# A change to a kernel

A Trainium2 kernel in Tile. Each change is traced through the code before it is run; then its result is given, and at the end why.

## The inputs

From the reference program:

~~~python
D_MODEL = 1024
BATCH = 1
SEQ = 512
DEPTH = 1
GRID_W = 64
CTX_LEN = 256
EPS = 1e-6
ROPE_THETA = 10000.0
V_HEAD_DIM = 128
QK_NOPE_DIM = 128
QK_ROPE_DIM = 64
Q_LORA_RANK = 256
KV_LORA_RANK = 256
MLA_HEADS = D_MODEL // (2 * V_HEAD_DIM)
MLA_WIDTH = MLA_HEADS * V_HEAD_DIM
QK_HEAD_DIM = QK_NOPE_DIM + QK_ROPE_DIM
Q_BLOCK = 128
HGRN_KEY_DIM = 128
HGRN_VAL_DIM = 128
HGRN_HEADS = D_MODEL // (2 * HGRN_VAL_DIM)
HGRN_WIDTH = HGRN_HEADS * HGRN_KEY_DIM
CHUNK = 64
MIX_WIDTH = MLA_WIDTH + HGRN_HEADS * HGRN_VAL_DIM
IN_SIZES = (Q_LORA_RANK, KV_LORA_RANK, QK_ROPE_DIM,
            HGRN_WIDTH, HGRN_WIDTH, HGRN_WIDTH, HGRN_WIDTH, HGRN_WIDTH)
IN_COLS = sum(IN_SIZES)
D_FF = -(-8 * D_MODEL // (3 * 256)) * 256
kernel_name = "hymba_mla_hgrn2_dit_block"
_drawn_inputs = setup_inputs
def setup_inputs(seed: int = 0) -> dict:
    key = jax.random.key(seed)
    ks = jax.random.split(key, 24)
    def nrm(k, shape, scale):
        return jax.random.normal(k, shape, jnp.float32) * scale
    def gain(k, shape):
        return 1.0 + nrm(k, shape, 0.05)
    return {
        "x": nrm(ks[0], (BATCH, SEQ, D_MODEL), 1.0),
        "c": nrm(ks[1], (BATCH, D_MODEL), 1.0),
        "ctx": nrm(ks[2], (BATCH, CTX_LEN, D_MODEL), 1.0),
        "c_ctx": nrm(ks[3], (D_MODEL,), 1.0),
        "w_mod": nrm(ks[4], (DEPTH, D_MODEL, 6 * D_MODEL), 0.5 * D_MODEL ** -0.5),
        "b_mod": nrm(ks[5], (DEPTH, 6 * D_MODEL), 0.02),
        "g_norm_mix": gain(ks[6], (DEPTH, D_MODEL)),
        "g_norm_ffn": gain(ks[7], (DEPTH, D_MODEL)),
        "w_in": nrm(ks[8], (DEPTH, D_MODEL, IN_COLS), D_MODEL ** -0.5),
        "g_q_norm": gain(ks[9], (DEPTH, Q_LORA_RANK)),
        "w_uq": nrm(ks[10], (DEPTH, Q_LORA_RANK, MLA_HEADS * QK_HEAD_DIM), Q_LORA_RANK ** -0.5),
        "g_kv_norm": gain(ks[11], (DEPTH, KV_LORA_RANK)),
        "w_ukv": nrm(ks[12], (DEPTH, KV_LORA_RANK, MLA_HEADS * (QK_NOPE_DIM + V_HEAD_DIM)), KV_LORA_RANK ** -0.5),
        "lb_fwd": nrm(ks[13], (DEPTH + 1, HGRN_WIDTH), 0.1),
        "lb_bwd": nrm(ks[14], (DEPTH + 1, HGRN_WIDTH), 0.1),
        "g_hgrn_norm": gain(ks[15], (DEPTH, HGRN_VAL_DIM)),
        "w_out": nrm(ks[16], (DEPTH, MIX_WIDTH, D_MODEL), MIX_WIDTH ** -0.5),
        "w_gate": nrm(ks[17], (DEPTH, D_MODEL, D_FF), D_MODEL ** -0.5),
        "w_up": nrm(ks[18], (DEPTH, D_MODEL, D_FF), D_MODEL ** -0.5),
        "w_down": nrm(ks[19], (DEPTH, D_FF, D_MODEL), D_FF ** -0.5),
        "g_final": gain(ks[20], (D_MODEL,)),
    }
def setup_inputs(seed=0):
    import zlib
    import numpy as np
    out = dict(_drawn_inputs(seed))
    spreads = {}
    factors = {'ctx': 5.502,
     'c_ctx': 2.919,
     'g_norm_mix': 3.839,
     'g_norm_ffn': 3.576,
     'g_q_norm': 8.0,
     'w_uq': 3.214,
     'g_kv_norm': 8.0,
     'lb_fwd': 7.306,
     'lb_bwd': 7.534,
     'g_hgrn_norm': 7.772}
    for name, (base, spread) in spreads.items():
        noise = np.random.default_rng([zlib.crc32(name.encode()), seed]).standard_normal(out[name].shape)
        drawn = base * np.exp(spread * noise) if base else spread * noise
        out[name] = __import__('jax').numpy.asarray(drawn.astype(out[name].dtype))
    for name, factor in factors.items():
        out[name] = (out[name] * factor).astype(out[name].dtype)
    return out
~~~

## The kernel

This version passes the check below. Parts that the changes do not touch are left out, as marked.

~~~python
import math
from contextlib import ExitStack
import numpy as np
import concourse.bass as bass
import concourse.tile as tile
from concourse import mybir
from concourse._compat import with_exitstack
F32 = mybir.dt.float32
F32R = mybir.dt.float32r
I32 = mybir.dt.int32
BF16 = mybir.dt.bfloat16
AF = mybir.ActivationFunctionType
ALU = mybir.AluOpType
AX = mybir.AxisListType
P = 128
DM = 1024
KT = DM // P
NL = 512
NC = 256
NT = NL + NC
NH = 4
CH = 64
NCH = NL // CH
DFF = 2816
FT = DFF // P
EPS = 1e-6
SCALE = 1.0 / math.sqrt(192.0)
UNIT = 1024
NW_IN = 25
VC = {}
# ... lines 31 to 35 left out
NVEC = _off
CC = {}
_off = 0
for _n, _w in (("ident", 128), ("sel", 2), ("cos", 512), ("sin", 512)):
    CC[_n] = (_off, _off + _w)
    _off += _w
NCST = _off
@with_exitstack
def block_kernel(ctx: ExitStack, tc: tile.TileContext, xT, ctxT, vec, cin, cst, msk, wm, wmt, wi, wqkv, wo, wgu, wd, out):
    nc = tc.nc
    def pool(name, side, bufs=1):
        return tc.alloc_tile_pool(name=name, bufs=bufs, side=side, reuse_waits="tile")
    psum = ctx.enter_context(tc.tile_pool(name="psum", bufs=4, space=bass.MemoryType.PSUM))
    uid = [0]
    def nm(s):
        uid[0] += 1
        return f"{s}_{uid[0]}"
    def big():
        return psum.tile([P, 2, 512], F32, tag="big", name=nm("big"), bufs=2)
    def sm():
        return psum.tile([P, 512], F32, tag="sm", name=nm("sm"), bufs=4)
    class prio:
        def __init__(self, n):
            self.n = n
        def __enter__(self):
            self.p = tc.cur_priority
            tc.cur_priority = max(0, self.p - self.n)
        def __exit__(self, *a):
            tc.cur_priority = max(self.p, tc.cur_priority + self.n)
    L0 = pool("L0", "left")
    cs = L0.tile([P, NCST], F32, name="cs")
    vc = L0.tile([P, NVEC], F32, name="vc")
    ones = L0.tile([P, P], F32, name="ones")
    epst = L0.tile([P, 1], F32, name="epst")
    nc.sync.dma_start(vc, vec)
    nc.vector.memset(ones, 1.0)
    nc.vector.memset(epst, EPS)
    epst2 = L0.tile([P, 1], F32, name="epst2")
    def V(name):
        a, b = VC[name]
        return vc[:, a:b]
    def C(name):
        a, b = CC[name]
        return cs[:, a:b]
    ident = C("ident")
    units = []
    for u in range(NW_IN):
        units.append(("wi", wi[u], UNIT))
    for u in range(4):
        units.append(("wqkv", wqkv[u], UNIT) if u != 1 else ("wqkv", wqkv[u][:, : UNIT // 2], UNIT // 2))
    for u in range(8):
        units.append(("wo", wo[u], UNIT))
    for u in range(2 * FT):
        units.append(("wgu", wgu[u], UNIT))
    for n in range(KT):
        for part in range(3):
            w = UNIT if part < 2 else DFF - 2 * UNIT
            units.append(("wd", wd[n][:, part * UNIT : part * UNIT + w], w))
    made = []
    stage = {"pool": L0, "f": 3, "s": 3}
    def make_unit(i):
        kind, src, w = units[i]
        f = L0.tile([P, UNIT], F32, tag="wf", name=nm("wf"), bufs=3)
        nc.sync.dma_start(f[:, :w], src)
        if kind == "wo" and i >= WO0 + 4:
            hi = stage["pool"].tile([P, UNIT], F32R, tag="rh", name=nm("rh"), bufs=4)
            lo = stage["pool"].tile([P, UNIT], F32R, tag="rl", name=nm("rl"), bufs=4)
        elif i == GU0 + 3:
            hi = N2.tile([P, UNIT], F32R, tag="xh", name=nm("xh"), bufs=1)
            lo = N2.tile([P, UNIT], F32R, tag="xl", name=nm("xl"), bufs=1)
        else:
            hi = L0.tile([P, UNIT], F32R, tag="wh", name=nm("wh"), bufs=3)
            lo = L0.tile([P, UNIT], F32R, tag="wl", name=nm("wl"), bufs=3)
        nc.scalar.copy(hi[:, :w], f[:, :w])
        nc.vector.tensor_sub(lo[:, :w], f[:, :w], hi[:, :w].bitcast(F32))
        made.append((hi, lo))
    WO0 = NW_IN + 4
    GU0 = WO0 + 8
    WD0 = GU0 + 2 * FT
    def prefetch(n):
        while len(made) < min(n, len(units)):
            make_unit(len(made))
    def unit(i, ahead=2):
        prefetch(i + 1 + ahead)
        return made[i]
    def mm3(o, L, R, start, stop):
        (lh, ll), (rh, rl) = L, R
        nc.tensor.matmul(o, lh, rh, start=start, stop=False, skip_group_check=True)
        nc.tensor.matmul(o, lh, rl, start=False, stop=False, skip_group_check=True)
        nc.tensor.matmul(o, ll, rh, start=False, stop=stop, skip_group_check=True)
    def sl(t, f):
        return f(t[0]), f(t[1])
    side = []
    def tick(n=1):
        for _ in range(n):
            for g in list(side[:3]):
                if next(g, 1):
                    side.remove(g)
    def drain():
        while side:
            tick()
    def rstd_sums(sqs, ntok):
        nb = ntok // P
        pss = sm()
        for b in range(nb):
            for j, s in enumerate(sqs):
                nc.tensor.matmul(pss[:, 2 * b : 2 * b + 2], s[:, b * P : (b + 1) * P], ones[:, 0:2],
                                 start=(j == 0), stop=(j == len(sqs) - 1), skip_group_check=True)
        return pss[:, 0 : 2 * nb : 2], nb
    def newton(r, t, v, n):
        for _ in range(n):
            nc.vector.tensor_mul(t, r, r)
            nc.vector.scalar_tensor_tensor(t, t, -0.5, v, op0=ALU.mult, op1=ALU.mult)
            nc.vector.scalar_tensor_tensor(r, t, 1.5, r, op0=ALU.add, op1=ALU.mult)
    def rstd_cols(tp, sums, dim, fast=False):
        src, n = sums
        v = tp.tile([P, 8], F32, tag="rs_v", name=nm("rsv"), bufs=2)[:, :n]
        t = tp.tile([P, 8], F32, tag="rs_t", name=nm("rst"), bufs=2)[:, :n]
        r = tp.tile([P, 8], F32, tag="rs_r", name=nm("rsr"), bufs=2)[:, :n]
        if fast:
            nc.scalar.activation(r, src, AF.Sqrt, bias=epst, scale=1.0 / dim)
            nc.vector.tensor_scalar(v, src, 1.0 / dim, EPS, op0=ALU.mult, op1=ALU.add)
            nc.vector.reciprocal(r, r)
            newton(r, t, v, 1)
        else:
            i = tp.tile([P, 8], I32, tag="rs_i", name=nm("rsi"), bufs=2)[:, :n]
            nc.vector.tensor_scalar(v, src, 1.0 / dim, EPS, op0=ALU.mult, op1=ALU.add)
            nc.vector.tensor_scalar(i, v.bitcast(I32), 1, None, op0=ALU.arith_shift_right)
            nc.vector.tensor_scalar(r.bitcast(I32), i, -1.0, float(0x5F3759DF), op0=ALU.mult, op1=ALU.add)
            newton(r, t, v, 3)
        return r, n
    def rstd_diag(tp, cols):
        r, nb = cols
        dg = tp.tile([P, 4, P], F32, tag="rs_d", name=nm("rsd"), bufs=1)
        for b in range(nb):
            if b % 2:
                nc.scalar.activation(dg[:, b, :], ident, AF.Copy, scale=r[:, b : b + 1])
            else:
                nc.vector.tensor_scalar(dg[:, b, :], ident, r[:, b : b + 1], None, op0=ALU.mult)
        return dg, nb
    def rstd_spread(diag):
        dg, nb = diag
        pb = sm()
        for b in range(nb):
            nc.tensor.matmul(pb[:, b * P : (b + 1) * P], ones, dg[:, b, :], start=True, stop=True,
                             skip_group_check=True)
        return pb
    def rstd_bcast(tp, sqs, ntok, dim, fast=False):
        return rstd_spread(rstd_diag(tp, rstd_cols(tp, rstd_sums(sqs, ntok), dim, fast)))
    D = pool("D", "right")
    E = pool("E", "right")
    sp256 = E.tile([P, 3, NC], F32, tag="kr", name="sp256", bufs=1)
    spk = E.tile([P, NT], F32, tag="kl", name="spk", bufs=1)
    n256 = [0]
    n512 = [0]
    def temp(n):
        if n == NL:
            n512[0] += 1
            if n512[0] % 3 == 0:
                return spk[:, :NL]
            return A.tile([P, n], F32, tag="t512", name=nm("t512"), bufs=2)
        n256[0] += 1
        return sp256[:, n256[0] % 3, :]
    wsp = []
    for p, tag, n in ((E, "eb", 3), (E, "ea", 2), (D, "da", 2), (D, "db", 2), (D, "dc", 2)):
        t = p.tile([P, n, UNIT], F32, tag=tag, name=nm("wms"), bufs=1)
        wsp += [t[:, i, :] for i in range(n)]
    B = pool("B", "right")
    hh = B.tile([P, KT, NL], F32R, name="hh")
    hl = B.tile([P, KT, NL], F32R, name="hl")
    gh = B.tile([P, KT, NC], F32R, name="gh")
    gl = B.tile([P, KT, NC], F32R, name="gl")
    A = pool("A", "right")
    xs = A.tile([P, KT, NL], F32, name="xs")
    xc = A.tile([P, KT, NC], F32, name="xc")
    csil = A.tile([P, KT, 32], F32, name="csil")
    nc.gpsimd.memset(csil, 0.0)
    ce = A.tile([P, 16], F32, name="ce")
# ... lines 214 to 217 left out
    def load_wm(n):
        while len(wms) < n:
            u = len(wms)
            f = wsp[u] if u < len(wsp) else A.tile([P, UNIT], F32, tag="wm", name=nm("wm"), bufs=5)
            nc.sync.dma_start(f, wm[u])
            wms.append(f)
# ... lines 224 to 237 left out
    lb = L0.tile([P, 8], F32, name="lb")
    oml = L0.tile([P, 8], F32, name="oml")
    lm = A.tile([P, 8], F32, name="lm")
    l0 = A.tile([P, 8], F32, name="l0")
    l1 = A.tile([P, 8], F32, name="l1")
# ... lines 243 to 252 left out
    dummy = A.tile([P, 1], F32, name="dummy")
    nc.scalar.activation(dummy, epst, AF.Sqrt)
    acl = A.tile([P, NL], F32, name="acl")
    acc = A.tile([P, NC], F32, name="acc")
    def squares(src, acc_, n):
        for k in range(KT):
            sq_ = temp(n) if k else acc_
            nc.scalar.activation(sq_, src[:, k, :], AF.Square)
            if k:
                nc.vector.tensor_add(acc_, acc_, sq_)
    squares(xs, acl, NL)
    rl, rc = acl, acc
    def modvec(k):
        ps = sm()
        for j in range(2):
            f = wms[2 * k + j]
            for kk in range(4):
                g = kk
                nc.tensor.matmul(ps[32 * g : 32 * g + 32, :256], csil[:, 4 * j + kk, :], f[:, kk * 256 : (kk + 1) * 256],
                                 start=(j == 0), stop=(j == 1), skip_group_check=True, tile_position=(0, 32 * g))
        sb = A.tile([P, 256], F32, tag="modsb", name=nm("modsb"), bufs=1) if k % 2 else spk[:, NL:]
        nc.vector.tensor_copy(sb, ps[:, :256])
        return sb
    def modsel(k, sb):
        p2 = sm()
        for j in range(2):
            nc.tensor.matmul(p2[:, 2 * j : 2 * j + 2], sb[:, j * P : (j + 1) * P], C("sel"), start=True, stop=True,
                             skip_group_check=True)
        ab = A.tile([P, 4], F32, tag="ab", name=nm("ab"), bufs=KT)
        nc.vector.tensor_scalar(ab[:, 0:2], p2[:, 0:2], bm[:, 8 + k : 9 + k], 1.0, op0=ALU.add, op1=ALU.add)
        nc.vector.tensor_scalar(ab[:, 0:2], ab[:, 0:2], V("gmix")[:, k : k + 1], None, op0=ALU.mult)
        nc.vector.tensor_scalar(ab[:, 2:4], p2[:, 2:4], bm[:, k : k + 1], None, op0=ALU.add)
        return ab
    def make_h(src, r, n, k, ab, j, oh, ol):
        t = temp(n)
        nc.vector.scalar_tensor_tensor(t, src[:, k, :], ab[:, j : j + 1], r, op0=ALU.mult, op1=ALU.mult)
        nc.scalar.activation(oh[:, k, :], t, AF.Identity, bias=ab[:, 2 + j : 3 + j])
        nc.vector.scalar_tensor_tensor(ol[:, k, :], t, ab[:, 2 + j : 3 + j], oh[:, k, :].bitcast(F32), op0=ALU.add,
                                       op1=ALU.subtract)
    bm = V("bmod")
    Cv = pool("Cv", "left")
    vt = Cv.tile([P, 6, 512], F32, name="vt")
    pw = sm()
    def warm(n):
        for _ in range(n):
            nc.tensor.matmul(pw[:, :P], ones, ones, start=True, stop=True, skip_group_check=True)
# ... lines 299 to 309 left out
    def g0_mm(k, tts):
        w = unit(k // 2, 2)
        R = sl(w, lambda t: t[:, (k % 2) * 512 : (k % 2) * 512 + 512])
        for tt in tts:
            if tt < 4:
                L = (hh[:, k, tt * P : (tt + 1) * P], hl[:, k, tt * P : (tt + 1) * P])
            else:
                L = (gh[:, k, (tt - 4) * P : (tt - 3) * P], gl[:, k, (tt - 4) * P : (tt - 3) * P])
            mm3(vacc[tt], L, R, k == 0, k == KT - 1)
    lag = 4
    for k in range(max(KT, lag + KT // 2)):
        if k < KT:
            g0_mm(k, (0,))
        if k + 1 < KT:
            abs_.append(modsel(k + 1, sb))
            make_h(xs, rl, NL, k + 1, abs_[k + 1], 0, hh, hl)
        if k == 1:
            squares(xc, acc, NC)
        if k == lag - 2:
            ccols = rstd_cols(A, rstd_sums([acc], NC), DM, fast=True)
        if k == lag - 1:
            rc = rstd_spread(rstd_diag(A, ccols))
            nc.scalar.copy(acc, rc[:, :NC])
            rc = acc
        if k < KT:
# ... lines 335 to 338 left out
        if k >= lag - 1:
            for kc in range((k + 1 - lag) * 2, min(KT, (k + 2 - lag) * 2)):
                make_h(xc, rc, NC, kc, abs_[kc], 1, gh, gl)
        if k == lag:
            vacc += [sm(), sm()]
# ... lines 344 to 346 left out
    for tt in range(6):
        if tt % 2:
            nc.scalar.copy(vt[:, tt, :], vacc[tt])
        else:
            nc.vector.tensor_copy(vt[:, tt, :], vacc[tt])
    A.release()
    onh = D.tile([P, NH, NL], F32R, tag="da", name="onh", bufs=1)
    onl = D.tile([P, NH, NL], F32R, tag="db", name="onl", bufs=1)
    shg = D.tile([P, NH, NL], F32, tag="dc", name="shg", bufs=1)
    krh = E.tile([P, NT], F32R, tag="kr", name="krh", bufs=1)
    krl = E.tile([P, NT], F32R, tag="kl", name="krl", bufs=1)
    cq = E.tile([P, 2, 2, NL], F32R, tag="ea", name="cq", bufs=1)
    ck = E.tile([P, 2, 2, NT], F32R, tag="eb", name="ck", bufs=1)
    cqh, cql, ckh, ckl = cq[:, 0], cq[:, 1], ck[:, 0], ck[:, 1]
    mod = L0.tile([P, 4, 8], F32, name="mod")
    scx = cs[:, CC["cos"][0] : CC["cos"][0] + DM]
    def late_mod(i):
        sc = scx
        f = L0.tile([P, UNIT], F32, tag="wf", name=nm("wl"), bufs=3)
        nc.sync.dma_start(f, wmt[i])
        acc = mod[:, i // 8, i % 8 : i % 8 + 1]
        nc.vector.scalar_tensor_tensor(f, f, 1.0, sc, op0=ALU.mult, op1=ALU.mult, accum_out=acc)
        if i % 8 == 7:
            nc.vector.tensor_add(mod[:, i // 8, :], mod[:, i // 8, :], bm[:, 16 + i - 7 : 17 + i])
    HG = pool("HG", "left")
    scs = HG.tile([P, DM], F32, tag="U", name="scs", bufs=2)
    nc.sync.dma_start(scx, cin.rearrange("(o c) -> o c", o=1).to_broadcast([P, DM]))
    nc.scalar.activation(scs, scx, AF.Sigmoid)
    nc.vector.tensor_mul(scx, scx, scs)
    mk = HG.tile([P, 2, P], I32, name="mk")
    reset = HG.tile([P, 16, 33], BF16, name="reset")
    nc.gpsimd.memset(reset, 0.0)
    nc.gpsimd.memset(reset[:, :, 0:1], 1.0)
    nc.sync.dma_start(mk, msk)
    fc = HG.tile([P, NC + 2], F32, name="fc")
    nc.gpsimd.memset(fc, 1.0)
    am = []
    for j in range(2):
        t = HG.tile([P, 4, P], F32, name=f"am{j}")
        nc.gpsimd.memset(t, 0.0)
        am.append(t)
    zr = HG.tile([P, P], F32R, name="zr")
    nc.gpsimd.memset(zr.bitcast(F32), 0.0)
    zc = zr.bitcast(BF16)
    def project(u, lat=True, ctx_=True, ahead=2):
        w = unit(u, ahead)
        ps = big()
        for k in range(KT):
            L = sl(w, lambda t: t[:, k * P : (k + 1) * P])
            if lat:
                mm3(ps[:, 0, :], L, (hh[:, k, :], hl[:, k, :]), k == 0, k == KT - 1)
            if ctx_:
                mm3(ps[:, 1, :NC], L, (gh[:, k, :], gl[:, k, :]), k == 0, k == KT - 1)
            if k in ((1, 4) if ctx_ else (3,)):
                tick()
        return ps.rearrange("p a b -> p (a b)")
    HU = 8
    def gates(h, d):
        ps = project(HU + 3 * h + 1 + d + (4 if h else 0))
        sg = HG.tile([P, NT], F32, tag="sg", name=nm("sg"), bufs=2)
        nc.scalar.activation(sg, ps[:, :NT], AF.Sigmoid)
        kk = HG.tile([P, NT], F32, tag="kk", name=nm("kk"), bufs=3)
        nc.scalar.activation(kk, ps[:, :NT], AF.Sigmoid, scale=-1.0)
        return sg, kk
    def hgrn_q(h):
        ps = project(HU + 3 * h + (4 if h else 0), ctx_=False)
        q = HG.tile([P, NL], F32, tag="q", name=nm("q"), bufs=2)
        nc.scalar.copy(q, ps[:, :NL])
        return q
    dirs = {}
    done = {-1, ("s2", -1, 1)}
    def hgrn_dir(h, d, sk, qd):
        sg, kk = sk
        while ("s2", h - 1 + d, 1 - d) not in done:
            yield
        col = d * 4 + h
        lbs, oms = lb[:, col : col + 1], oml[:, col : col + 1]
        s3 = sg[:, :NL].rearrange("p (c t) -> p c t", t=CH)
        G = HG.tile([P, 2, NCH, 33], F32, tag="G", name=nm("G"), bufs=1)
        nc.scalar.activation(G[:, 0], s3[:, :, 32::-1], AF.Identity, scale=oms, bias=lbs)
        nc.scalar.activation(G[:, 1], s3[:, :, 31:64], AF.Identity, scale=oms, bias=lbs)
        nc.scalar.activation(fc[:, 1 : NC + 1], sg[:, NL:NT], AF.Identity, scale=oms, bias=lbs)
        S = HG.tile([P, 2, NCH, 33], F32, tag="S", name=nm("S"), bufs=1)
        nc.vector.tensor_tensor_scan(S.rearrange("p a c t -> p (a c t)"), G.rearrange("p a c t -> p (a c t)"),
                                     reset.rearrange("p a t -> p (a t)"), 1.0, op0=ALU.mult, op1=ALU.max)
        W = HG.tile([P, NC], F32, tag="W", name=nm("W"), bufs=1)
        if d == 0:
            nc.vector.tensor_tensor_scan(W[:, ::-1], fc[:, 2 : NC + 2][:, ::-1], zc, 1.0, op0=ALU.mult, op1=ALU.max)
        else:
            nc.vector.tensor_tensor_scan(W, fc[:, 0:NC], zc, 1.0, op0=ALU.mult, op1=ALU.max)
        kc = kk[:, NL:NT]
        nc.vector.scalar_tensor_tensor(kc, kc, oms, W, op0=ALU.mult, op1=ALU.mult)
        I = G
        nc.vector.reciprocal(I, S)
        for _ in range(2 if h == 1 else 1):
# ... lines 442 to 445 left out
        qt = HG.tile([P, NCH, CH], F32, tag="qt", name=nm("qt"), bufs=2)
        q3 = q.rearrange("p (c t) -> p c t", t=CH)
        k3 = kk[:, :NL].rearrange("p (c t) -> p c t", t=CH)
        if d == 0:
            nc.vector.scalar_tensor_tensor(k3[:, :, 0:32], k3[:, :, 0:32], oms, S[:, 0, :, 31::-1], op0=ALU.mult, op1=ALU.mult)
# ... lines 451 to 460 left out
        er = HG.tile([P, 2, NCH], F32, tag="er", name=nm("er"), bufs=2)
        nc.scalar.copy(er[:, 0, :], elast)
        nc.vector.tensor_mul(er[:, 1, :], eref, elast)
        qg = HG.tile([P, NCH, CH], F32, tag="qg", name=nm("qg"), bufs=2)
        nc.vector.tensor_mul(qg, qt, eref.rearrange("p (c o) -> p c o", o=1).to_broadcast([P, NCH, CH]))
        done.add(("s2", h, d))
        qf = qt.rearrange("p c t -> p (c t)")
        for _ in range(1 if h == NH - 1 else 3):
            yield
        pt2 = sm()
        cT = HG.tile([P, 2, P], F32, tag="cT", name=nm("cT"), bufs=1)
        for j in range(2):
            nc.tensor.transpose(pt2[:, j * P : (j + 1) * P], kk[:, NL + j * P : NL + (j + 1) * P], ident)
        nc.scalar.copy(cT.rearrange("p j t -> p (j t)"), pt2[:, : 2 * P])
        pt = sm()
        kT = HG.tile([P, 4, P], F32, tag="kT", name=nm("kT"), bufs=1)
        for j in range(4):
            nc.tensor.transpose(pt[:, j * P : (j + 1) * P], kk[:, j * P : (j + 1) * P], ident)
        nc.scalar.copy(kT.rearrange("p j t -> p (j t)"), pt)
        if h == NH - 1:
            yield
        pa = sm()
        nc.tensor.matmul(pa, zr, hh[:, 0, :], start=True, stop=False, skip_group_check=True)
        for j in range(4):
            for g in range(4):
                t0, n = (0, 64) if (g % 2) == d else (32 * (1 - d), 32)
                t0 += j * P + (g // 2) * CH
                s0 = j * P + g * 32
                nc.tensor.matmul(pa[32 * g : 32 * g + 32, t0 : t0 + n], kk[:, s0 : s0 + 32], qf[:, t0 : t0 + n],
                                 start=False, stop=True, skip_group_check=True, tile_position=(0, 32 * g))
        with prio(100):
            p4 = pa.rearrange("p (j t) -> p j t", t=P)
            nc.vector.copy_predicated(am[d], mk[:, d : d + 1, :].to_broadcast([P, 4, P]), p4)
        yield
        order = list(range(NCH)) if d == 0 else list(range(NCH - 1, -1, -1))
        vh = vt[:, :, h * P : (h + 1) * P]
        kv = [sm(), sm()]
        for j in range(2):
            nc.tensor.matmul(kv[1 - d][:, :P], cT[:, j, :], vh[:, 4 + j, :], start=(j == 0), stop=(j == 1),
                             skip_group_check=True)
        where = {0: kv[1 - d][:, :P]}
        cnt = [0, 0]
        cnt[1 - d] = 1
        for i in range(NCH - 1):
            c = order[i]
            par = c % 2
            t = kv[par][:, cnt[par] * P : (cnt[par] + 1) * P]
            cnt[par] += 1
            r0 = par * CH
            nc.tensor.matmul(t, kT[r0 : r0 + CH, c // 2, :], vh[r0 : r0 + CH, c // 2, :], start=True, stop=True, tile_position=(r0, 0),
                             skip_group_check=True)
            where[i + 1] = t
        with prio(-100):
            U = HG.tile([P, NCH, P], F32, tag="U", name=nm("U"), bufs=2)
            nc.scalar.copy(U[:, order[0], :], where[0])
            for i in range(1, NCH):
                c0, c1 = order[i - 1], order[i]
                nc.scalar.activation(U[:, c1, :], where[i], AF.Copy, scale=er[:, 0, c0 : c0 + 1])
                nc.vector.scalar_tensor_tensor(U[:, c1, :], U[:, c0, :], er[:, 1, c0 : c0 + 1], U[:, c1, :], op0=ALU.mult, op1=ALU.add)
        dirs[h, d] = (qg, U)
    def hgrn_out(h):
        while (h, 0) not in dirs or (h, 1) not in dirs or "hg" not in done:
            yield
        a2 = HG.tile([P, 4, P], F32, tag="a2", name=nm("a2"), bufs=1)
        nc.gpsimd.tensor_add(a2, am[0], am[1])
        for _ in range(3 if h % 2 else 1):
            yield
        po = sm()
        for j in range(4):
            t = po[:, j * P : (j + 1) * P]
            nc.tensor.matmul(t, a2[:, j, :], vt[:, j, h * P : (h + 1) * P], start=True, stop=False,
                             skip_group_check=True)
            for d in range(2):
                qg, U = dirs[h, d]
                for g in range(2):
                    c = 2 * j + g
                    nc.tensor.matmul(t[g * CH : (g + 1) * CH, :], qg[:, c, :], U[:, c, :], start=False,
                                     stop=(g == 1 and d == 1), skip_group_check=True, tile_position=(0, g * CH))
        done.add(h)
        sq = HG.tile([P, P], F32, tag="st", name=nm("osq"), bufs=1)
        ss = HG.tile([P, 4], F32, tag="rs_s", name=nm("oss"), bufs=1)
        for j in range(4):
            nc.scalar.activation(sq, po[:, j * P : (j + 1) * P], AF.Square, accum_out=ss[:, j : j + 1])
        rr, _ = rstd_cols(HG, (ss, 4), P, fast=h == NH - 1)
        w = HG.tile([P, 4, P], F32, tag="rs_d", name=nm("ow"), bufs=1)
# ... lines 546 to 548 left out
        for _ in range(4):
            yield
        pt = sm()
        for j in range(4):
            nc.tensor.transpose(pt[:, j * P : (j + 1) * P], w[:, j, :], ident)
        gon = V("gon")[:, 0:1]
        nc.scalar.activation(onh[:, h, :], pt, AF.Copy, scale=gon)
        nc.vector.scalar_tensor_tensor(onl[:, h, :], pt, gon, onh[:, h, :].bitcast(F32), op0=ALU.mult,
                                       op1=ALU.subtract)
    def hg_pass():
        acc = [big(), big()]
        acc = [acc[0][:, 0, :], acc[0][:, 1, :], acc[1][:, 0, :], acc[1][:, 1, :]]
        for u in range(4):
            w = unit(HU + 3 + u)
            for tt in range(4):
                for kk in range(2):
                    k = 2 * u + kk
                    mm3(acc[tt], (hh[:, k, tt * P : (tt + 1) * P], hl[:, k, tt * P : (tt + 1) * P]),
                        sl(w, lambda t: t[:, kk * 512 : kk * 512 + 512]), k == 0, k == KT - 1)
                if u == 3:
                    nc.scalar.activation(shg[:, tt, :], acc[tt], AF.Sigmoid)
                    nc.vector.tensor_mul(shg[:, tt, :], acc[tt], shg[:, tt, :])
                if tt == 1:
                    tick()
            tick()
            mods(3)
        done.add("hg")
    def mla_pass():
        acc = [big(), big()]
        acc = [acc[0][:, 0, :], acc[0][:, 1, :], acc[1][:, 0, :], acc[1][:, 1, :], sm()[:, :256], sm()[:, :256]]
        ss = HG.tile([P, 12], F32, tag="mss", name="mss")
        X = [HG.tile([P, 2, 512], F32, tag="U", name=nm("mx"), bufs=2) for _ in range(2)]
        Xc = HG.tile([P, 2, 256], F32, tag="qt", name="mxc", bufs=2)
        junk = HG.tile([P, 256], F32, tag="W", name="mjunk", bufs=1)
        def norm(tts):
            c0 = 2 * tts[0] if tts[0] < 4 else 8
            n = 4 if tts[0] < 4 else 2
            for tt in tts:
                for part in range(2 if tt < 4 else 1):
                    c = 2 * tt + part if tt < 4 else 4 + tt
                    nc.scalar.activation(junk, acc[tt][:, part * 256 : part * 256 + 256], AF.Square,
                                         accum_out=ss[:, c : c + 1])
            rr, _ = rstd_cols(HG, (ss[:, c0 : c0 + n], n), 256)
            with prio(100):
                for i, tt in enumerate(tts):
                    if tt < 4:
                        for part in range(2):
                            p = slice(part * 256, part * 256 + 256)
                            nc.vector.tensor_scalar(X[tt // 2][:, tt % 2, p], acc[tt][:, p], rr[:, 2 * i + part : 2 * i + part + 1],
                                                    None, op0=ALU.mult)
                    else:
                        nc.vector.tensor_scalar(Xc[:, tt - 4, :], acc[tt], rr[:, i : i + 1], None, op0=ALU.mult)
        for u in range(4):
            w = unit(4 + u)
            for tt in range(6):
                for kk in range(2):
                    k = 2 * u + kk
                    if tt < 4:
                        L = (hh[:, k, tt * P : (tt + 1) * P], hl[:, k, tt * P : (tt + 1) * P])
                    else:
                        L = (gh[:, k, (tt - 4) * P : (tt - 3) * P], gl[:, k, (tt - 4) * P : (tt - 3) * P])
                    c0 = kk * 512 + (0 if tt < 4 else 256)
                    mm3(acc[tt], L, sl(w, lambda t: t[:, c0 : kk * 512 + 512]), k == 0, k == KT - 1)
                if u == 3 and tt % 2:
                    norm((tt - 1, tt))
            mods((6, 2, 0, 0)[u])
        return X, Xc
    def mla_feats(X, Xc):
        yield
        for j in range(4):
            o, g, i = (cq, V("gq"), j) if j < 2 else (ck, V("gkv"), j - 2)
            segs = [(0, 4, [X[t // 2][:, t % 2, j * P : (j + 1) * P] for t in range(4)])]
            if j >= 2:
                segs.append((NL, 2, [Xc[:, t, i * P : (i + 1) * P] for t in range(2)]))
            for a, n, src in segs:
                ps = sm()
                for t in range(n):
                    nc.tensor.transpose(ps[:, t * P : (t + 1) * P], src[t], ident)
                w = n * P
                gc = g[:, i : i + 1]
                nc.scalar.activation(o[:, 0, i, a : a + w], ps[:, :w], AF.Copy, scale=gc)
                nc.vector.scalar_tensor_tensor(o[:, 1, i, a : a + w], ps[:, :w], gc, o[:, 0, i, a : a + w].bitcast(F32),
                                               op0=ALU.mult, op1=ALU.subtract)
            yield
    SWAP = [i ^ 16 for i in range(32)]
    SWAP = [i ^ 16 for i in range(32)]
    def mla_kpe():
        ps = project(KPU)
        kp = HG.tile([P, NL], F32, tag="q", name=nm("kp"), bufs=2)
        m = HG.tile([P, NL], F32, tag="sg", name=nm("kpm"), bufs=2)
        nc.vector.tensor_mul(kp[0:64, :], ps[0:64, :NL], C("cos")[0:64, :])
        nc.vector.tensor_mul(kp[64:128, :], ps[64:128, :NL], C("sin")[64:128, :])
        nc.scalar.copy(m[0:64, :], kp[64:128, :])
        nc.vector.tensor_add(kp[0:64, :], kp[0:64, :], m[0:64, :])
        for src, c in ((ps[0:64, NL:NT], slice(NL, NT)), (kp[0:64, :], slice(0, NL))):
            for r in (slice(0, 64), slice(64, 128)):
                nc.scalar.copy(krh[r, c], src)
                nc.vector.tensor_sub(krl[r, c], src, krh[0:64, c].bitcast(F32))
    KPU = HU + 16
    nm_ = [0]
    lim_ = [12]
    def mods(n):
        for _ in range(n):
            if nm_[0] < lim_[0]:
                late_mod(nm_[0])
                nm_[0] += 1
    side.append(mla_feats(*mla_pass()))
    qd = {}
    for h in range(NH):
        qd[h] = hgrn_q(h)
        tick()
        s0 = gates(h, 0)
        side.append(hgrn_dir(h, 0, s0, qd))
        tick()
        s1 = gates(h, 1)
        side += [hgrn_dir(h, 1, s1, qd), hgrn_out(h)]
        tick()
        if h == 0:
            hg_pass()
            mods(12 - nm_[0])
            nc.sync.dma_start(cs[:, CC["cos"][0] :], cst[:, CC["cos"][0] :])
    mla_kpe()
    tick()
    B.release()
    F1 = pool("F1", "right")
    qnh = F1.tile([P, NH, NL], F32R, name="qnh")
    qnl = F1.tile([P, NH, NL], F32R, name="qnl")
    qs = F1.tile([P, NH, NL], F32R, name="qs")
    vh = F1.tile([P, 6, 512], F32R, name="vh")
    vl = F1.tile([P, 6, 512], F32R, name="vl")
    QU = NW_IN
    wv = unit(QU)
    half = lambda w, k: (w[0][:, k * 512 : k * 512 + 512], w[1][:, k * 512 : k * 512 + 512])
    def make_k(h):
        for a, w in ((0, NL), (NL, NC)):
            ps = sm()[:, :w]
            for k in range(2):
                L = sl(half(wk, k), lambda t: t[:, h * P : (h + 1) * P])
                mm3(ps, L, (ckh[:, k, a : a + w], ckl[:, k, a : a + w]), k == 0, k == 1)
            nc.scalar.copy(knh[:, h, a : a + w], ps)
            nc.vector.tensor_sub(knl[:, h, a : a + w], ps, knh[:, h, a : a + w].bitcast(F32))
    def make_q(h):
        ps = big()[:, 0, :]
        for k in range(2):
            L = sl(half(wq_n, k), lambda t: t[:, h * P : (h + 1) * P])
            mm3(ps, L, (cqh[:, k, :], cql[:, k, :]), k == 0, k == 1)
        nc.scalar.activation(qnh[:, h, :], ps, AF.Copy, scale=SCALE)
        nc.vector.scalar_tensor_tensor(qnl[:, h, :], ps, SCALE, qnh[:, h, :].bitcast(F32), op0=ALU.mult,
                                       op1=ALU.subtract)
    def make_qr(p):
        ps = sm()
        for k in range(2):
            c0 = k * 256 + p * P
            mm3(ps, sl(wq_r, lambda t: t[:, c0 : c0 + P]), (cqh[:, k, :], cql[:, k, :]), k == 0, k == 1)
        m1 = HG.tile([P, NL], F32, tag="q", name=nm("m1"), bufs=2)
        m2 = HG.tile([P, NL], F32, tag="sg", name=nm("m2"), bufs=2)
        with prio(-100):
            nc.vector.stream_shuffle(m2, ps, SWAP)
            nc.vector.scalar_tensor_tensor(m1, ps, SCALE, C("cos"), op0=ALU.mult, op1=ALU.mult)
            nc.vector.scalar_tensor_tensor(m2, m2, SCALE, C("sin"), op0=ALU.mult, op1=ALU.mult)
            nc.vector.tensor_add(m1, m1, m2)
            for j in range(2):
                h = 2 * p + j
                a, b = (slice(0, 64), slice(64, 128)) if j == 0 else (slice(64, 128), slice(0, 64))
                nc.scalar.copy(qs[a, h, :], m1[a, :])
                nc.vector.tensor_sub(qs[b, h, :], m1[a, :], qs[a, h, :].bitcast(F32))
    def make_v(t2):
        ps = big()
        for i in range(2):
            tt = 2 * t2 + i
            for k in range(2):
                mm3(ps[:, i, :], (ckh[:, k, tt * P : (tt + 1) * P], ckl[:, k, tt * P : (tt + 1) * P]), half(wv, k),
                    k == 0, k == 1)
            nc.scalar.copy(vh[:, tt, :], ps[:, i, :])
            nc.vector.tensor_sub(vl[:, tt, :], ps[:, i, :], vh[:, tt, :].bitcast(F32))
# ... lines 724 to 731 left out
    scs = HG.tile([P, DM], F32, tag="U", name="scs", bufs=2)
# ... lines 733 to 744 left out
    knh = F2.tile([P, NH, NT], F32R, name="knh")
    knl = F2.tile([P, NH, NT], F32R, name="knl")
    krl1 = F2.tile([P, NT], F32R, name="krl1")
# ... lines 748 to 750 left out
    krl = [krl, krl1]
    G_ = pool("G", "left")
    wk = unit(QU + 3, 0)
    make_k(0)
    def wout_mm(ps, n, ks, a, w):
        u = unit(WO0 + n, 2)
        for k in ks:
            L = sl(u, lambda t: t[:, k * P : (k + 1) * P])
            R = (omh[:, k, a : a + w], oml_[:, k, a : a + w]) if k < 4 else (onh[:, k - 4, a : a + w], onl[:, k - 4, a : a + w])
            mm3(ps[:, :w], L, R, k == 4, k == 3)
    def wout_a(n):
        ps = sm()
        wout_mm(ps, n, range(4, 8), 0, NL)
        return ps
    def scores(h, t):
        ps = big()
# ... lines 767 to 773 left out
        st = G_.tile([P, 4], F32, tag="ast", name=nm("ast"), bufs=4)
        nc.vector.tensor_reduce(st[:, 0:1], f, AX.X, ALU.max, negate=True)
        p = G_.tile([P, NT], F32, tag="pp", name=nm("pp"), bufs=3)
# ... lines 777 to 783 left out
    def transp(h, t, p, pth, ptl):
        qsl = slice(t * P, (t + 1) * P)
        for a, n in ((0, 4), (4, 2)):
            ps = sm()
            for j in range(n):
                nc.tensor.transpose(ps[:, j * P : (j + 1) * P], p[:, (a + j) * P : (a + j + 1) * P], ident)
            f = ps[:, : n * P].rearrange("p (j t) -> p j t", t=P)
            nc.scalar.copy(pth[:, a : a + n, qsl], f)
            nc.vector.tensor_sub(ptl[:, a : a + n, qsl], f, pth[:, a : a + n, qsl].bitcast(F32))
    def pv(h, pth, ptl):
        ps = sm()
        for j in range(6):
            c = slice(h * P, (h + 1) * P)
            mm3(ps, (vh[:, j, c], vl[:, j, c]), (pth[:, j, :], ptl[:, j, :]), j == 0, j == 5)
        nc.scalar.copy(omh[:, h, :], ps)
        nc.vector.tensor_sub(oml_[:, h, :], ps, omh[:, h, :].bitcast(F32))
# ... lines 800 to 803 left out
    for i in range(len(seq)):
# ... lines 805 to 808 left out
        if i == NH - 1:
            omh = E.tile([P, NH, NL], F32R, tag="ea", name="omh", bufs=1)
            oml_ = E.tile([P, NH, NL], F32R, tag="eb", name="oml", bufs=1)
# ... lines 812 to 815 left out
        if t == 0:
            pt_of[h] = (G_.tile([P, 6, NL], F32R, tag="pth", name=nm("pth"), bufs=1),
                        G_.tile([P, 6, NL], F32R, tag="ptl", name=nm("ptl"), bufs=1))
# ... lines 819 to 829 left out
    x1 = X1.tile([P, KT, NL], F32, name="x1")
    H2 = pool("H2", "left")
    h2h = H2.tile([P, KT, NL], F32R, name="h2h")
    h2l = H2.tile([P, KT, NL], F32R, name="h2l")
# ... lines 834 to 838 left out
    def add_sq(key, src, n):
        if n == 0:
            t = N2.tile([P, 256], F32, tag=f"sqa{key}", name=nm("sqa"), bufs=1)
            sqa[key] = [t]
            nc.scalar.activation(t, src, AF.Square)
        else:
            t = N2.tile([P, 256], F32, tag="sqt", name=nm("sqt"), bufs=4)
            nc.scalar.activation(t, src, AF.Square)
            if n < KT - 1:
                nc.vector.tensor_add(sqa[key][0], sqa[key][0], t)
            else:
                sqa[key].append(t)
    def wout(n, a, w):
        if n < len(wps):
            ps = wps[n]
        else:
            ps = sm()
            wout_mm(ps, n, range(4, 8), a, w)
        wout_mm(ps, n, range(0, 4), a, w)
        nc.vector.scalar_tensor_tensor(x1[:, n, a : a + w], ps[:, :w], mod[:, 0, n : n + 1], x1[:, n, a : a + w],
                                       op0=ALU.mult, op1=ALU.add)
        for b in range(a, a + w, 256):
            add_sq(b, x1[:, n, b : b + 256], n)
    def norm2(a):
# ... lines 863 to 866 left out
        for n in range(KT):
            t = N2.tile([P, 256], F32, tag="n2", name=nm("n2"), bufs=2)
# ... lines 869 to 879 left out
    msc = L0.tile([P, 8], F32, name="msc")
# ... lines 881 to 892 left out
    FF = pool("FF", "left")
    ah = FF.tile([P, FT, NL], F32R, name="ah")
    al = FF.tile([P, FT, NL], F32R, name="al")
    def gu_mm(ps, j, u, a, w):
        for k in range(KT):
            L = sl(u, lambda t: t[:, k * P : (k + 1) * P])
            mm3(ps[:, j, a : a + w], L, (h2h[:, k, a : a + w], h2l[:, k, a : a + w]), k == 0, k == KT - 1)
    def gu_act(n, ps):
        sg = FF.tile([P, NL], F32, tag="sgl", name=nm("sgl"), bufs=2)
        nc.scalar.activation(sg, ps[:, 0, :], AF.Silu)
        nc.vector.tensor_mul(sg, sg, ps[:, 1, :])
        nc.scalar.copy(ah[:, n, :], sg)
        nc.vector.tensor_sub(al[:, n, :], sg, ah[:, n, :].bitcast(F32))
# ... lines 906 to 918 left out
        ps = big()
# ... lines 920 to 923 left out
    def ffn_down(n, a, w):
        us = [unit(WD0 + 3 * n + j, 2 - j) for j in range(3)]
        ps = sm()
        for k in range(FT):
            L = sl(us[k // 8], lambda t: t[:, (k % 8) * P : (k % 8 + 1) * P])
            mm3(ps[:, :w], L, (ah[:, k, a : a + w], al[:, k, a : a + w]), k == 0, k == FT - 1)
            if k in (3, 9):
                tick()
        nc.vector.scalar_tensor_tensor(x1[:, n, a : a + w], ps[:, :w], mod[:, 3, n : n + 1], x1[:, n, a : a + w],
                                       op0=ALU.mult, op1=ALU.add)
        for b in range(a, a + w, 256):
            add_sq(b, x1[:, n, b : b + 256], n)
    nc.scalar.activation(epst2, epst, AF.Sqrt)
    def final(a):
        w = 256
        dg = rstd_diag(N2, rstd_cols(N2, rstd_sums(sqa[a], w), DM, fast=True))
        yield
        pb = rstd_spread(dg)
        for n in range(KT):
            nc.vector.scalar_tensor_tensor(x1[:, n, a : a + w], x1[:, n, a : a + w], V("gfin")[:, n : n + 1],
                                           pb[:, :w], op0=ALU.mult, op1=ALU.mult)
            if n % 2:
                e = nc.sync if n % 4 == 1 else nc.scalar
                e.dma_start(out[a // 256, :, n - 1 : n + 1, :], x1[:, n - 1 : n + 1, a : a + w])
# ... lines 948 to 951 left out
    ffn_down(KT - 1, 256, 256)
    side.append(final(256))
    drain()
    FF.release()
# ... lines 956 to 959 left out
def _shape_constants():
    c = np.zeros((P, NCST), np.float32)
    c[:, CC["ident"][0] : CC["ident"][1]] = np.eye(P, dtype=np.float32)
    inv = (1.0 / (np.float32(10000.0) ** (np.arange(0, 32, 2, dtype=np.float32) / np.float32(32)))).astype(np.float32)
    n = np.arange(NL)
    ang = np.concatenate([(n // 64).astype(np.float32)[:, None] * inv, (n % 64).astype(np.float32)[:, None] * inv], 1)
    cos, sin = np.cos(ang.astype(np.float64)), np.sin(ang.astype(np.float64))
    for d in range(64):
        a, i = d // 32, d % 32
        f = a * 16 + i % 16
        sg = -1.0 if i < 16 else 1.0
        for r in (d, d + 64):
            c[r, CC["cos"][0] : CC["cos"][1]] = cos[:, f]
            c[r, CC["sin"][0] : CC["sin"][1]] = sg * sin[:, f]
    a = CC["sel"][0]
    for p in range(P):
        if p % 32 < 2:
            c[p, a + p % 32] = 1.0
    s, t = np.meshgrid(np.arange(P), np.arange(P), indexing="ij")
    same = (s // CH) == (t // CH)
    m = np.zeros((P, 2, P), np.int32)
    m[:, 0, :] = same & (s <= t)
    m[:, 1, :] = same & (s >= t)
    return c, m
def _tiles(w):
    k, n = w.shape
    return w.reshape(k // P, P, n // P, P).transpose(2, 1, 0, 3).reshape(n // P, P, k)
def kernel(**inputs):
    import concourse.bacc as bacc
    from concourse.bass_utils import run_bass_kernel_spmd
    f = {k: np.asarray(v) for k, v in inputs.items()}
    ct = np.ascontiguousarray
    w_in, w_mod = f["w_in"][0], f["w_mod"][0]
    kt = lambda w: w.reshape(KT, P, -1).transpose(1, 0, 2)
    col = lambda v: v.reshape(-1, P).T
    arr = {}
    arr["xT"] = ct(kt(f["x"][0].T))
    arr["ctxT"] = ct(kt(f["ctx"][0].T))
    arr["vec"] = ct(np.concatenate([
        col(f["c"][0]), col(f["c_ctx"]), col(f["b_mod"][0]), col(f["g_norm_mix"][0]), col(f["g_norm_ffn"][0]),
        col(f["g_q_norm"][0]), col(f["g_kv_norm"][0]),
        col(f["lb_fwd"][0]), col(f["lb_bwd"][0]), col(f["lb_fwd"][1]), col(f["lb_bwd"][1]),
        col(f["g_hgrn_norm"][0]), col(f["g_final"])], axis=1))
    arr["cin"] = ct(f["c"][0])
    arr["cst"], arr["msk"] = _shape_constants()
    mods = kt(w_mod)
    wm = []
    for k in range(KT):
        g = np.concatenate([mods[:, :, DM + k * P : DM + (k + 1) * P], mods[:, :, k * P : (k + 1) * P]], axis=2)
        wm += [g[:, 0:4].reshape(P, UNIT), g[:, 4:8].reshape(P, UNIT)]
    arr["wm"] = ct(np.stack(wm))
    arr["wmt"] = ct(w_mod[:, 2 * DM :].T.reshape(32, P, DM))
    names = ("cq", "ckv", "kpe", "hq", "hi", "hg", "ff", "fb")
    sizes = (256, 256, 64, 512, 512, 512, 512, 512)
    offs = np.cumsum((0,) + sizes)
    part = {n: w_in[:, offs[i] : offs[i + 1]] for i, n in enumerate(names)}
    hi, hg, cc = kt(part["hi"]), kt(part["hg"]), kt(np.concatenate([part["cq"], part["ckv"]], axis=1))
    wi = [w[:, 2 * j : 2 * j + 2].reshape(P, UNIT) for w in (hi, cc) for j in range(4)]
    tl = {n: _tiles(part[n]) for n in ("hq", "ff", "fb")}
    for h in range(NH):
        wi += [tl["hq"][h], tl["ff"][h], tl["fb"][h]]
        if h == 0:
            wi += [hg[:, 2 * j : 2 * j + 2].reshape(P, UNIT) for j in range(4)]
    swap = np.arange(64) ^ 16
    kp = part["kpe"]
    wi += [_tiles(np.concatenate([kp, kp[:, swap]], axis=1))[0]]
    arr["wi"] = ct(np.stack(wi))
    wq = f["w_uq"][0].reshape(2, P, NH, 192).transpose(1, 0, 2, 3)
    wkv = f["w_ukv"][0].reshape(2, P, NH, 256).transpose(1, 0, 2, 3)
    rr = np.zeros((P, UNIT), np.float32)
    rr[:, : UNIT // 2] = wq[..., 128:].reshape(P, UNIT // 2)
    arr["wqkv"] = ct(np.stack([wkv[..., 128:].reshape(P, UNIT), rr, wq[..., :128].reshape(P, UNIT),
                               wkv[..., :128].reshape(P, UNIT)]))
    arr["wo"] = ct(_tiles(f["w_out"][0]))
    wg, wu = _tiles(f["w_gate"][0]), _tiles(f["w_up"][0])
    arr["wgu"] = ct(np.stack([wg, wu], axis=1).reshape(2 * FT, P, UNIT))
    arr["wd"] = ct(_tiles(f["w_down"][0]))
    nc = bacc.Bacc("TRN2", target_bir_lowering=False, num_devices=1)
    args, feed = [], {}
    for name, a in arr.items():
        feed[f"in_{name}_dram"] = a
        args.append(nc.dram_tensor(f"in_{name}_dram", a.shape, mybir.dt.from_np(a.dtype), kind="ExternalInput").ap())
    args.append(nc.dram_tensor("out_0_dram", (2, P, KT, 256), F32, kind="ExternalOutput").ap())
# ... lines 1043 to 1045 left out
    o = r.results[0]["out_0_dram"]
    return ct(o.transpose(0, 3, 2, 1).reshape(1, NL, DM))
~~~

## The check

Each version is built for the chip and then run in the instruction-level simulator with its race detector on. The run must end, and the outputs must be finite and agree with the reference within bounds. A version can fail by a data race, a semaphore race, a deadlock, NaN or inf, wrong values, a read of memory that it has not written, or a refusal by the build. The simulator fills memory that was never written with NaN and refuses most reads of bytes that still belong to an earlier tile. Tile gives a tile its slot at its first write; tiles of one tag take their slots in the order in which the code first writes them, while other ready work may be reordered; a deadlock over slots is found when the kernel is built. The race detector takes semaphore waits and drains, with what follows from them, as order. Queue order serves between TensorE's matmuls and transposes, except in the row-tile case below; on another engine it does not order a compute instruction's write after an earlier compute instruction's read, whatever the distance. It also counts as data races, when nothing orders them, two engines on one PSUM bank and 32-partition quadrant, reads included; two matmuls from different row tiles of one tiling mode into one bank and quadrant; and two Pool instructions in which different Q7 cores both read or both write the same 16 partitions, the cores being counted from each operand's start partition. A wait on an engine's compute instruction covers its earlier compute instructions. Most reads of SBUF or PSUM bytes last written under another tensor's name are refused, padding included.

## Change 1, to the kernel above

~~~diff
--- before.py
+++ after.py
@@ -80,7 +80,7 @@
     ident = C("ident")
     units = []
     for u in range(NW_IN):
-        units.append(("wi", wi[u], UNIT))
+        units.append(("wi", wi[u], UNIT) if u < NW_IN - 1 else ("kp", wi[u][:, : UNIT // 2], UNIT // 2))
     for u in range(4):
         units.append(("wqkv", wqkv[u], UNIT) if u != 1 else ("wqkv", wqkv[u][:, : UNIT // 2], UNIT // 2))
     for u in range(8):
@@ -106,8 +106,14 @@
         else:
             hi = L0.tile([P, UNIT], F32R, tag="wh", name=nm("wh"), bufs=3)
             lo = L0.tile([P, UNIT], F32R, tag="wl", name=nm("wl"), bufs=3)
-        nc.scalar.copy(hi[:, :w], f[:, :w])
-        nc.vector.tensor_sub(lo[:, :w], f[:, :w], hi[:, :w].bitcast(F32))
+        if kind == "kp":
+            f3 = f[:, :w].rearrange("p (k c) -> p k c", c=64)
+            h3 = hi.rearrange("p (k s c) -> p k s c", s=2, c=64)
+            nc.scalar.copy(h3[:, :, 0], f3)
+            nc.vector.tensor_sub(h3[:, :, 1], f3, h3[:, :, 0].bitcast(F32))
+        else:
+            nc.scalar.copy(hi[:, :w], f[:, :w])
+            nc.vector.tensor_sub(lo[:, :w], f[:, :w], hi[:, :w].bitcast(F32))
         made.append((hi, lo))
     WO0 = NW_IN + 4
     GU0 = WO0 + 8
@@ -385,8 +391,8 @@
         t = HG.tile([P, 4, P], F32, name=f"am{j}")
         nc.gpsimd.memset(t, 0.0)
         am.append(t)
-    zr = HG.tile([P, P], F32R, name="zr")
-    nc.gpsimd.memset(zr.bitcast(F32), 0.0)
+    zr = HG.tile([P, P], F32, name="zr")
+    nc.gpsimd.memset(zr, 0.0)
     zc = zr.bitcast(BF16)
     def project(u, lat=True, ctx_=True, ahead=2):
         w = unit(u, ahead)
@@ -480,17 +486,17 @@
         if h == NH - 1:
             yield
         pa = sm()
-        nc.tensor.matmul(pa, zr, hh[:, 0, :], start=True, stop=False, skip_group_check=True)
         for j in range(4):
             for g in range(4):
-                t0, n = (0, 64) if (g % 2) == d else (32 * (1 - d), 32)
-                t0 += j * P + (g // 2) * CH
+                t0 = j * P + (g // 2) * CH
                 s0 = j * P + g * 32
-                nc.tensor.matmul(pa[32 * g : 32 * g + 32, t0 : t0 + n], kk[:, s0 : s0 + 32], qf[:, t0 : t0 + n],
-                                 start=False, stop=True, skip_group_check=True, tile_position=(0, 32 * g))
+                nc.tensor.matmul(pa[32 * g : 32 * g + 32, t0 : t0 + CH], kk[:, s0 : s0 + 32], qf[:, t0 : t0 + CH],
+                                 start=True, stop=True, skip_group_check=True, tile_position=(0, 32 * g))
         with prio(100):
             p4 = pa.rearrange("p (j t) -> p j t", t=P)
-            nc.vector.copy_predicated(am[d], mk[:, d : d + 1, :].to_broadcast([P, 4, P]), p4)
+            for g in range(2):
+                r = slice(g * CH, (g + 1) * CH)
+                nc.vector.copy_predicated(am[d][r, :, r], mk[r, d : d + 1, r].to_broadcast([CH, 4, CH]), p4[r, :, r])
         yield
         order = list(range(NCH)) if d == 0 else list(range(NCH - 1, -1, -1))
         vh = vt[:, :, h * P : (h + 1) * P]
@@ -631,19 +637,28 @@
                                                op0=ALU.mult, op1=ALU.subtract)
             yield
     SWAP = [i ^ 16 for i in range(32)]
-    SWAP = [i ^ 16 for i in range(32)]
     def mla_kpe():
-        ps = project(KPU)
-        kp = HG.tile([P, NL], F32, tag="q", name=nm("kp"), bufs=2)
-        m = HG.tile([P, NL], F32, tag="sg", name=nm("kpm"), bufs=2)
-        nc.vector.tensor_mul(kp[0:64, :], ps[0:64, :NL], C("cos")[0:64, :])
-        nc.vector.tensor_mul(kp[64:128, :], ps[64:128, :NL], C("sin")[64:128, :])
-        nc.scalar.copy(m[0:64, :], kp[64:128, :])
-        nc.vector.tensor_add(kp[0:64, :], kp[0:64, :], m[0:64, :])
-        for src, c in ((ps[0:64, NL:NT], slice(NL, NT)), (kp[0:64, :], slice(0, NL))):
-            for r in (slice(0, 64), slice(64, 128)):
-                nc.scalar.copy(krh[r, c], src)
-                nc.vector.tensor_sub(krl[r, c], src, krh[0:64, c].bitcast(F32))
+        w, _ = unit(KPU)
+        ps = big()
+        for k in range(KT):
+            for i in range(2):
+                for o, n, t in ((ps[:, 0, :], NL, (hh, hl)), (ps[:, 1, :NC], NC, (gh, gl))):
+                    nc.tensor.matmul(o, w[:, k * P : (k + 1) * P], t[i][:, k, :n], start=(k == 0 and i == 0),
+                                     stop=(k == KT - 1 and i == 1), skip_group_check=True)
+            if k in (1, 4):
+                tick()
+        ps = ps.rearrange("p a b -> p (a b)")
+        kp = HG.tile([P, NT], F32, tag="kk", name=nm("kp"), bufs=3)
+        m = HG.tile([P, NT], F32, tag="sg", name=nm("kpm"), bufs=2)
+        nc.scalar.copy(m[0:64, :], ps[64:128, :NT])
+        nc.vector.tensor_add(kp[0:64, :], ps[0:64, :NT], m[0:64, :])
+        nc.vector.stream_shuffle(m[0:64, :NL], kp[0:64, :NL], SWAP)
+        nc.vector.tensor_mul(kp[0:64, :NL], kp[0:64, :NL], C("cos")[0:64, :])
+        nc.vector.tensor_mul(m[0:64, :NL], m[0:64, :NL], C("sin")[0:64, :])
+        nc.vector.tensor_add(kp[0:64, :NL], kp[0:64, :NL], m[0:64, :NL])
+        for r in (slice(0, 64), slice(64, 128)):
+            nc.scalar.copy(krh[r, :], kp[0:64, :])
+            nc.vector.tensor_sub(krl[r, :], kp[0:64, :], krh[0:64, :].bitcast(F32))
     KPU = HU + 16
     nm_ = [0]
     lim_ = [12]
@@ -1020,9 +1035,8 @@
         wi += [tl["hq"][h], tl["ff"][h], tl["fb"][h]]
         if h == 0:
             wi += [hg[:, 2 * j : 2 * j + 2].reshape(P, UNIT) for j in range(4)]
-    swap = np.arange(64) ^ 16
-    kp = part["kpe"]
-    wi += [_tiles(np.concatenate([kp, kp[:, swap]], axis=1))[0]]
+    wi += [np.zeros((P, UNIT), np.float32)]
+    wi[-1][:, : UNIT // 2] = kt(part["kpe"]).reshape(P, UNIT // 2)
     arr["wi"] = ct(np.stack(wi))
     wq = f["w_uq"][0].reshape(2, P, NH, 192).transpose(1, 0, 2, 3)
     wkv = f["w_ukv"][0].reshape(2, P, NH, 256).transpose(1, 0, 2, 3)
~~~

### Trace

1. Hunks in order.
- `units`: unit 24 becomes kind "kp", width 512.
- `make_unit`: for "kp", `hi` (tag "wh") viewed as [P, 8, 2, 64] receives high and low halves; `lo` (tag "wl") is allocated but not written.
- `zr`: F32R becomes F32; `zc` stays its BF16 view.
- `hgrn_dir`: the zeroing matmul into `pa` (tag "sm") goes; 16 matmuls write 64 columns each with `start=True`; `copy_predicated` splits into two 64-partition pieces.
- `mla_kpe`: own matmul loop into `big()`; `kp` moves to tag "kk" [P, 768], `m` stays "sg" at [P, 768]; a `stream_shuffle`; `krh`, `krl` written whole.
- Host: unit 24 holds `kt(part["kpe"])` in columns 0..511.

2. Unit indices. `KPU = HU + 16` = 24 = `NW_IN - 1`. The host list has 8 + 3·4 + 4 + 1 = 25 units, agreeing. `kt(kpe)` is [128, 8, 64], flattened as (k c), which `f3` with c=64 undoes. Only `f[:, :512]` is loaded and only that is read. `h3` spans 8·2·64 = 1024 columns: s=0 by ScalarE, s=1 by VectorE, so all of `hi` is written. `w[:, k*P:(k+1)*P]` is [hi_k | lo_k]: k=0 columns 0..127, k=7 columns 896..1023. Both writers output F32R as in the other branch. The index arithmetic holds.

3. The unwritten `lo`. Does it break the "wl" rotation? A slot is given at the first write, and `w, _ = unit(KPU)` discards `lo`, so it never takes a slot and nothing reads it. Units 25 and 26, prefetched with ahead 2, take "wl" slots freed by units 21 and 22, whose readers lie earlier in program order. Slot pressure falls. Whether the builder accepts a tile with no access, the Trainium skill does not say; this stays a risk, not a finding.

4. `zr`. Its remaining reader is the scan through `zc` ([P, 256] BF16, matching NC), written by `nc.gpsimd.memset(zr, 0.0)` over all 512 bytes per partition. Same tile, zero bits. Closed.

5. `pa` matmuls. Quadrant g, block j writes columns j·128 + (g//2)·64 to +64. j=0: g=0,1 write 0..63, g=2,3 write 64..127. j=3: g=0 writes 384..447, g=3 writes 448..511. Does `start=True` damage earlier blocks? The Trainium skill, PSUM — Partial Sum Buffer, states that the first-matmul flag clears written-bits over bank × quadrants, not data. Each matmul is a complete group, so nothing accumulates later and earlier columns keep their values. All sixteen use row position 0 with K=128, differing only in column tile, so the row-tile conflict does not arise.

6. Reads of `pa`. g=0 reads `p4[0:64, j, 0:64]`, columns j·128..j·128+63 on quadrants 0,1: exactly written. g=1 reads `p4[64:128, j, 64:128]`: written by quadrants 2,3. The off-diagonal blocks, unwritten now, are not read. `am[d]` off-diagonal stays at the memset 0, as the mask `same` left it before. Mask and destination start at the same partition (0 or 64), so the two SBUF operands share a quadrant; one PSUM input only. Besides zeroing `pa`, the removed matmul carried a read of `zr` and `hh`; the slot wait on the "sm" bank passes to the first new matmul as first writer.

7. New values in `pa`. For d=0, odd g, columns 0..31 of the chunk are newly computed: keys 32..63 against queries 0..31, where s > t and the mask is 0. Can they overflow? The lines forming `qt` and most of `k3` (451 to 460) are left out. From the printed lines, `S` is a cumulative product of at most 32 gates from the chunk middle and `I` its reciprocal; `k3[:, :, 0:32]` is scaled by `S`, so the excluded block pairs two growing factors. Gates are lb + (1−lb)·sigmoid, with projections of standard deviation near 4 and lb logits differing by about 1, so lb is typically 0.1 to 0.9. The mean log gate for lb = 0.05 is about −1.2; 32 steps give e^38, the product of two e^77, below the fp32 limit e^88, and only in the corner entry of an extreme channel. The extreme of 1024 channels is about 3.3σ·1.05 = 3.5, lb ≈ 0.03; saturated gates give log −3.4, open gates 0, intermediate ones less, mean about −1.3 to −1.5, spread about 1.4 per step. Over 64 steps the sum is about −90 ± 11.

8. This corrects the comfort of step 7: for the lowest-lb channels the corner product 1/(product of about 64 gates) reaches e^88 to e^100 in some of 8 chunks. The factor (1−f) and |q| (about 4) shift this little. A second estimate: with z ~ N(0, 4.3), E[log(0.03 + 0.97·sigmoid z)]: z < −4 (18%) gives −3.3, −4..−2 (14%) −2.6, −2..0 (18%) −1.25, 0..2 (18%) −0.32, the rest −0.03: sum −0.59 −0.36 −0.23 −0.06 −0.01 = −1.25. Over 64 steps: −80, deviation 1.3·8 = 10. With 8 chunks, several such channels and serially independent tokens, one exceedance of 88.7 is likely if a channel has lb near 0.03; at lb = 0.05 the mean is −70 and it is rarer. So inf in `pa` is plausible. That the passing code skips precisely this quarter block fits either this or time saving.

9. Does an inf reach anything? The entries have mask 0, and `copy_predicated` copies only where the mask is set, so `am[d]` stays finite. Each matmul overwrites, and the bank's next user starts its own group. An inf or NaN would exist only in PSUM, as matmul output and as an operand view of `copy_predicated`. The outputs are unaffected; the check counts NaN or inf on the way, so this depends on the overflow occurring.

10. `mla_kpe` sums. Two groups, banks 0 and 1 of `big`, each started at k=0, i=0 and interleaved; separate banks keep the bits apart. Partitions 0..63 hold w_hi·(h_hi+h_lo), 64..127 w_lo·(h_hi+h_lo). `ps[:, :NT]` covers bank 0 and columns 0..255 of bank 1, all written. `tensor_add` has one PSUM and one SBUF input, starting at 0; it follows the ScalarE PSUM read through `m`, so the banks are not shared at once.

11. Rope. The shuffle with i^16 within 32-partition groups equals the old host swap `arange(64) ^ 16`. It reads `kp` before the in-place `cos` multiply and overwrites `m` after the add; Tile tracks both. Context columns 512..767 stay unrotated, as before. `cos`/`sin` are loaded after h=0. In the r=64..128 pass both SBUF inputs start at 0.

12. Slots. "kk" has 3 slots: heads (3,0), (3,1) hold two; `kp` needs that of (2,1), whose last readers are the transposes and `pa` matmuls. `hgrn_dir(3,0)` needs ("s2",2,1), and (2,1) then yields three times, with ticks in gates(3,1) and in the `mla_kpe` loop, so those readers are most likely traced earlier. "sg" use is unchanged in count. Space does not grow.

13. Weighing. No race, unwritten read or value error follows from the printed lines. The leading fault is overflow in the newly computed masked block of step 8, likely with these enlarged `lb` and gain factors, though it rests partly on omitted lines and is discarded by the mask. A refusal over `lo` is a smaller risk. The forecast is inf arising in the `pa` matmul.

Verdict before the run: it produces NaN or inf (chance of passing: 42 in 100).

### Result

The version produced NaN or inf.

~~~text
NonfiniteError: sm_163_1201 has 4 nonfinite elements, 0.0244140625%
~~~

## Trying a fix

Step 8 found it. `sm_163_1201` is likely `pa`: 4 elements are 0.0244140625% of 16384, the 64 × 4 × 64 view that one `copy_predicated` reads. A repair must neither compute nor read the excluded half block, so both loops take its narrower range.

~~~diff
--- before.py
+++ after.py
@@ -489,13 +489,16 @@
         for j in range(4):
             for g in range(4):
-                t0 = j * P + (g // 2) * CH
+                t0, n = (0, CH) if (g % 2) == d else (32 * (1 - d), 32)
+                t0 += j * P + (g // 2) * CH
                 s0 = j * P + g * 32
-                nc.tensor.matmul(pa[32 * g : 32 * g + 32, t0 : t0 + CH], kk[:, s0 : s0 + 32], qf[:, t0 : t0 + CH],
+                nc.tensor.matmul(pa[32 * g : 32 * g + 32, t0 : t0 + n], kk[:, s0 : s0 + 32], qf[:, t0 : t0 + n],
                                  start=True, stop=True, skip_group_check=True, tile_position=(0, 32 * g))
         with prio(100):
             p4 = pa.rearrange("p (j t) -> p j t", t=P)
-            for g in range(2):
-                r = slice(g * CH, (g + 1) * CH)
-                nc.vector.copy_predicated(am[d][r, :, r], mk[r, d : d + 1, r].to_broadcast([CH, 4, CH]), p4[r, :, r])
+            for g in range(4):
+                t0, n = (0, CH) if (g % 2) == d else (32 * (1 - d), 32)
+                t0 += (g // 2) * CH
+                r, c = slice(32 * g, 32 * g + 32), slice(t0, t0 + n)
+                nc.vector.copy_predicated(am[d][r, :, c], mk[r, d : d + 1, c].to_broadcast([32, 4, n]), p4[r, :, c])
         yield
         order = list(range(NCH)) if d == 0 else list(range(NCH - 1, -1, -1))
~~~

Each quadrant's copy reads exactly the 64 or 32 columns per block that its matmuls wrote, so no overflowed corner and no unwritten word is touched. Skipped entries of `am` keep their memset zero. Four copies replace two, all with mask and destination on one start partition; no slot or byte is added. The rewritten `mla_kpe` may still hide a fault, but its sums and halves agree by hand. Chance of passing: 85 in 100.

The patched version passed the check.

The run confirms that without the excluded block the check passes; the patched version was not run on a chip. It cures the fault, since the overflowing product is no longer formed, and gives up the uniform 64-column matmuls and the two-piece copy. "must neither compute nor read" is too strong: the kernel above reads that block after its `zr` matmul has zeroed it. No run tested `mla_kpe` or the narrowed copies alone.

## Why change 1 failed

The deciding rule is inferred from the message and the two runs: a nonfinite element in the data that a `copy_predicated` reads stops the run, whether or not its mask rejects it. The percentage gives 16384 elements, which fits the view that one copy reads and not the 32 × 64 = 2048 elements that one `pa` matmul writes. Before the change, `t0, n = (0, 64) if (g % 2) == d else (32 * (1 - d), 32)` kept the block from being formed, and the `zr` matmul filled its columns. By the code `am[d]` would stay finite, so likely only the checker objects; this was not run on a chip.

The trace in hindsight. Step 8 decided the case by withdrawing the comfort of step 7, and its sums add up; step 9 placed the values in `pa`. Steps 7 and 8 rested on left-out lines forming `qt` and `k3` and on a guessed gate distribution; step 12 guessed the trace order for the "kk" slots. The failing run bears out the overflow and shows that masked elements count. The unwritten `lo` and the "kk" slot order also stand in the patched version, so the build accepts both and the simulator runs them.

To carry over. When a change makes an instruction read computed entries that a mask discards, make sure that those entries are finite too. Estimate their magnitude, above all where both operands can grow large, as reciprocals of cumulative gate products do. A block that the earlier code skipped may overflow fp32 even though it is never copied out.
